# A change to a kernel

A Trainium2 kernel in Tile. Each change is traced through the code before it is run; then its result is given, and at the end why.

## The inputs

From the reference program:

~~~python
D_MODEL = 1024
BATCH = 1
SEQ = 512
DEPTH = 2
CHUNK = 64
HEAD_DIM = 128
EPS = 1e-6
N_HEADS_A = 4
A_WIDTH = N_HEADS_A * HEAD_DIM
IDX_HEADS = 8
IDX_DIM = 64
IDX_TOPK_MAX = 256
N_HEADS_B = 4
GLA_DK = 64
GLA_DV = 128
GLA_GATE_RANK = 16
GLA_TAU = 16.0
B_WIDTH = N_HEADS_B * GLA_DV
N_HEADS_C = 8
C_WIDTH = N_HEADS_C * HEAD_DIM
SB_QBLOCK = 128
ROPE_THETA = 500000.0
ROPE_FRACTION = 4
D_FF = 4 * D_MODEL
N_EVEN = (DEPTH + 1) // 2
N_ODD = DEPTH // 2
AB_SIZES = (
    A_WIDTH, A_WIDTH, A_WIDTH,
    IDX_HEADS * IDX_DIM, IDX_DIM, IDX_HEADS,
    N_HEADS_B * GLA_DK, N_HEADS_B * GLA_DK,
    B_WIDTH,
    GLA_GATE_RANK,
    B_WIDTH,
)
AB_PROJ = sum(AB_SIZES)
kernel_name = "hybrid_dsa_gla_stickbreak_encoder"
_drawn_inputs = setup_inputs
def setup_inputs(seed: int = 0) -> dict:
    key = jax.random.key(seed)
    ks = jax.random.split(key, 16)
    f32 = jnp.float32
    def w(k, shape, fan_in):
        return jax.random.normal(k, shape, f32) * fan_in ** -0.5
    def gain(k, shape):
        return 1.0 + 0.02 * jax.random.normal(k, shape, f32)
    return {
        "x": jax.random.normal(ks[0], (BATCH, SEQ, D_MODEL), f32),
        "g_mix": gain(ks[1], (DEPTH, D_MODEL)),
        "g_ffn": gain(ks[2], (DEPTH, D_MODEL)),
        "w_in_ab": w(ks[3], (N_EVEN, D_MODEL, AB_PROJ), D_MODEL),
        "gq_a": gain(ks[4], (N_EVEN, HEAD_DIM)),
        "gk_a": gain(ks[5], (N_EVEN, HEAD_DIM)),
        "w_gate_up": w(ks[6], (N_EVEN, GLA_GATE_RANK, N_HEADS_B * GLA_DK), GLA_GATE_RANK),
        "b_gate": 0.1 * jax.random.normal(ks[7], (N_EVEN, N_HEADS_B * GLA_DK), f32),
        "g_gla": gain(ks[8], (N_EVEN, GLA_DV)),
        "w_out_ab": w(ks[9], (N_EVEN, A_WIDTH + B_WIDTH, D_MODEL), A_WIDTH + B_WIDTH),
        "w_in_c": w(ks[10], (N_ODD, D_MODEL, 3 * C_WIDTH), D_MODEL),
        "gq_c": gain(ks[11], (N_ODD, HEAD_DIM)),
        "gk_c": gain(ks[12], (N_ODD, HEAD_DIM)),
        "w_out_c": w(ks[13], (N_ODD, C_WIDTH, D_MODEL), C_WIDTH),
        "w_up": w(ks[14], (DEPTH, D_MODEL, D_FF), D_MODEL),
        "w_down": w(ks[15], (DEPTH, D_FF, D_MODEL), D_FF),
    }
def setup_inputs(seed=0):
    import zlib
    import numpy as np
    out = dict(_drawn_inputs(seed))
    spreads = {}
    factors = {'gq_a': 8.0, 'gk_a': 8.0, 'b_gate': 2.892, 'g_gla': 5.989, 'gq_c': 8.0, 'gk_c': 8.0}
    for name, (base, spread) in spreads.items():
        noise = np.random.default_rng([zlib.crc32(name.encode()), seed]).standard_normal(out[name].shape)
        drawn = base * np.exp(spread * noise) if base else spread * noise
        out[name] = __import__('jax').numpy.asarray(drawn.astype(out[name].dtype))
    for name, factor in factors.items():
        out[name] = (out[name] * factor).astype(out[name].dtype)
    return out
~~~

## The kernel

This version passes the check below.

~~~python
import bisect
import math
from contextlib import ExitStack, contextmanager
import numpy as np
import concourse.bass as bass
import concourse.tile as tile
from concourse import mybir
from concourse._compat import with_exitstack
F = mybir.dt.float32
R = mybir.dt.float32r
U8 = mybir.dt.uint8
AF = mybir.ActivationFunctionType
OP = mybir.AluOpType
AX = mybir.AxisListType
P = 128
D = 1024
S = 512
NT = S // P
KT = D // P
DFF = 4 * D
EPS = 1e-6
NEG = -1.0e30
FMIN = -3.4028234663852886e38
TOPK = 128
HA = 4
IH = 8
ID = 64
HB = 4
DK = 64
HC = 8
TAU = 16.0
CHUNK = 64
THETA = 500000.0
O_QA, O_KA, O_VA, O_IQ, O_IK, O_IW, O_QB, O_KB, O_VB, O_GL, O_OG = (
    0, 512, 1024, 1536, 2048, 2112, 2120, 2376, 2632, 3144, 3160)
ROOM = {"sl": 67, "bank": 8, "raw": 3, "whi": 3, "wlo": 3}
RESERVE = {"sl": 14, "bank": 2, "raw": 0, "whi": 0, "wlo": 0}
WINDOW = {"sl": 400, "bank": 200, "raw": 0, "whi": 0, "wlo": 0}
LEVELS = [1, 2, 4, 8, 16, 32, 64, 128, 256]
def plan():
    out = []
    def tm(w, c0):
        for k in range(0, KT, 2):
            out.append(("tm", w, k, c0))
    def fm(w, c0, k0=0, nk=KT):
        out.append(("fm", w, k0, c0, nk))
    def mlp(layer):
        for half in range(2):
            for f in range(16):
                fm(("w_up", layer), (half * 16 + f) * P)
            for d in range(KT):
                for q in range(2):
                    fm(("w_down", layer), d * P, half * 16 + q * 8)
    ab = ("w_in_ab", 0)
    tm(ab, O_IQ)
    out.append(("misc",))
    fm(ab, O_QB)
    fm(ab, O_QB + P)
    fm(ab, O_KB)
    fm(ab, O_KB + P)
    tm(ab, O_VB)
    tm(ab, O_KA)
    for i in range(4):
        fm(ab, O_OG + i * P)
    tm(ab, O_QA)
    tm(ab, O_VA)
    for half in (4, 0):
        for d in range(0, KT, 2):
            out.append(("fm2", ("w_out_ab", 0), half, d * P))
    mlp(0)
    c = ("w_in_c", 0)
    fm(c, 0)
    fm(c, D)
    tm(c, 2 * D)
    for h in range(1, HC):
        if h == 4:
            tm(c, 2 * D + 512)
        fm(c, h * P)
        fm(c, D + h * P)
    for half in (0, 4):
        for d in range(0, KT, 2):
            out.append(("fm2", ("w_out_c", 0), half, d * P))
    mlp(1)
    return out
def const_tables():
    def rope(d, width):
        rot = d // 4
        half = rot // 2
        inv = np.power(np.float32(THETA), -np.arange(half, dtype=np.float32) * np.float32(2.0) / np.float32(rot)).astype(np.float32)
        ang = (np.arange(S, dtype=np.float32)[:, None] * inv[None, :]).astype(np.float32)
        c = np.cos(ang.astype(np.float64)).astype(np.float32)
        s = np.sin(ang.astype(np.float64)).astype(np.float32)
        cc = np.concatenate([c, c], 1).reshape(NT, P, rot).transpose(1, 0, 2).reshape(P, -1)
        ss = np.concatenate([-s, s], 1).reshape(NT, P, rot).transpose(1, 0, 2).reshape(P, -1)
        return cc, ss
    i = np.arange(P)
    ident = np.eye(P, dtype=np.float32)
    tri = np.where(i[None, :] >= i[:, None], NEG, 0.0).astype(np.float32)
    chunk0 = np.where((i[:, None] < CHUNK) & (i[None, :] >= CHUNK), NEG, 0.0).astype(np.float32)
    ca, sa = rope(P, 32)
    ci, si = rope(ID, 16)
    table = np.concatenate([ident, tri, chunk0, ca, sa, ci, si], 1).astype(np.float32)
    masks = []
    for m in LEVELS[:7]:
        t = np.arange(64)
        masks.append(((i[:, None] // (2 * m)) == (t[None, :] // m)) & ((i[:, None] % (2 * m)) < m))
    return np.ascontiguousarray(table), np.ascontiguousarray(np.concatenate(masks, 1).astype(np.float32))
class Program:
    LATENCY = 0.12
    def __init__(self, nc, room, reserve, window):
        self.nc, self.room, self.reserve, self.window = nc, room, reserve, window
        self.ops, self.shift = [], 0
        self.last_write, self.reads, self.users = {}, {}, {}
        self.vector, self.scalar, self.gpsimd, self.tensor, self.sync = (
            Engine(self, e) for e in ("vector", "scalar", "gpsimd", "tensor", "sync"))
    @contextmanager
    def ahead(self, n):
        self.shift += n
        yield
        self.shift -= n
    def add(self, engine, name, call, outs, ins):
        i = len(self.ops)
        deps = set()
        onames = {a.tensor.name for a in outs}
        inames = {a.tensor.name for a in ins} - onames
        for t in onames:
            deps.update(self.reads.get(t, ()))
        for t in onames | inames:
            if t in self.last_write:
                deps.add(self.last_write[t])
        for t in onames:
            self.last_write[t], self.reads[t] = i, []
        for t in inames:
            self.reads.setdefault(t, []).append(i)
        tiles = {}
        for a in outs + ins:
            tag = getattr(a.tensor, "tag", None)
            if tag is not None:
                tiles[a.tensor.name] = next((r for r in self.room if tag.startswith(r + "_")), None)
        for t in tiles:
            self.users[t] = self.users.get(t, 0) + 1
        self.ops.append(dict(engine=engine, call=call, deps=deps, tiles=tiles, prio=i - self.shift,
                             cost=self.cost(engine, name, outs, ins), dma=name == "dma_start"))
    def cost(self, engine, name, outs, ins):
        out = outs[0]
        n = max(math.prod(a.shape[1:]) for a in outs + ins)
        if name == "dma_start":
            return 0.06 if engine == "sync" else 1.0
        if engine == "tensor":
            n = max(math.prod(out.shape[1:]), 64)
            return n * (1 if ins[0].dtype == R else 2 if name == "transpose" else 4) / 2400
        psum = any(a.space == bass.MemoryType.PSUM for a in ins)
        if engine == "scalar":
            small = sum(1 for a in ins[1:] + outs[1:])
            return 0.00084 * n + (0.05 if psum else 0.09) + 0.093 * small + (4.2 if name == "silu" else 0)
        if engine == "vector":
            fast = not psum and (name in ("memset", "tensor_copy", "tensor_scalar"))
            return 0.065 + n * (0.00052 if fast else 0.00104)
        return 0.1 + n * (0.0009 if name == "memset" else 0.0023)
    def issue(self):
        ops = self.ops
        after = [[] for _ in ops]
        left = [0] * len(ops)
        for i, op in enumerate(ops):
            left[i] = len(op["deps"])
            for d in op["deps"]:
                after[d].append(i)
        est = [0.0] * len(ops)
        engines = ("tensor", "scalar", "vector", "gpsimd", "sync")
        free = {e: 0.0 for e in engines}
        avail = {e: set() for e in engines}
        for i, op in enumerate(ops):
            if not left[i]:
                avail[op["engine"]].add(i)
        places = {tag: [0.0] * n for tag, n in self.room.items()}
        users = dict(self.users)
        placed, tile_end = set(), {}
        dma_free, first, done = 0.0, 0, [False] * len(ops)
        order = []
        def need(i):
            when = est[i]
            want = {}
            for t, tag in ops[i]["tiles"].items():
                if tag is not None and t not in placed:
                    want[tag] = want.get(tag, 0) + 1
            for tag, n in want.items():
                spare = 0 if i - first < self.window[tag] else self.reserve[tag]
                if len(places[tag]) < n + spare:
                    return None
                when = max(when, places[tag][n - 1])
            return when
        for _ in ops:
            best = None
            for e in engines:
                cand = [(w, i) for w, i in ((need(i), i) for i in avail[e]) if w is not None]
                if not cand:
                    continue
                t = max(free[e], min(w for w, _ in cand))
                if best is not None and t >= best[0]:
                    continue
                _, i = min((ops[i]["prio"], i) for w, i in cand if w <= t + 1e-9)
                best = (t, e, i)
            if best is None:
                raise RuntimeError(f"no instruction can be issued; first left: {first} {ops[first]}, places {places}")
            t, e, i = best
            op = ops[i]
            avail[e].remove(i)
            done[i] = True
            order.append(i)
            free[e] = t + op["cost"]
            end = free[e]
            if op["dma"]:
                dma_free = max(dma_free, end) + 1.6
                end = dma_free + 2.0
            for tile_, tag in op["tiles"].items():
                if tag is None:
                    continue
                if tile_ not in placed:
                    placed.add(tile_)
                    places[tag].pop(0)
                tile_end[tile_] = max(tile_end.get(tile_, 0.0), end)
                users[tile_] -= 1
                if not users[tile_]:
                    bisect.insort(places[tag], tile_end[tile_] + self.LATENCY)
            for j in after[i]:
                lat = 0.0 if e == "tensor" == ops[j]["engine"] else self.LATENCY
                est[j] = max(est[j], end + lat)
                left[j] -= 1
                if not left[j]:
                    avail[ops[j]["engine"]].add(j)
            while first < len(ops) and done[first]:
                first += 1
        self.makespan = max(free.values())
        for i in order:
            ops[i]["ins"] = ops[i]["call"]()
class Engine:
    def __init__(self, program, name):
        self.program, self.name = program, name
    def __getattr__(self, what):
        fn = getattr(getattr(self.program.nc, self.name), what)
        def record(*args, **kw):
            aps = [a for a in args if hasattr(a, "tensor")]
            outs, ins = aps[:1], aps[1:]
            for k, a in kw.items():
                if hasattr(a, "tensor"):
                    (outs if k == "accum_out" else ins).append(a)
            self.program.add(self.name, what, lambda: fn(*args, **kw), outs, ins)
        return record
@with_exitstack
def body(ctx: ExitStack, tc, xT, wch, wmisc, wgu, small, table, masks, out, tap=None):
    PSUM = bass.MemoryType.PSUM
    prog = Program(tc.nc, ROOM, RESERVE, WINDOW)
    V, A, G, T, Y = prog.vector, prog.scalar, prog.gpsimd, prog.tensor, prog.sync
    const = ctx.enter_context(tc.tile_pool(name="const", bufs=1))
    wpool = ctx.enter_context(tc.tile_pool(name="wpool", bufs=3))
    slots = ctx.enter_context(tc.tile_pool(name="slots", bufs=1))
    tiny = ctx.enter_context(tc.tile_pool(name="tiny", bufs=1))
    psum = ctx.enter_context(tc.tile_pool(name="psum", bufs=1, space=PSUM))
    def sl(dt=F, shape=(P, S)):
        return slots.tile(list(shape), dt, name="sl", tag="sl", bufs=ROOM["sl"])
    def acc_bank(shape=(P, S)):
        return psum.tile(list(shape), F, name="bank", tag="bank", bufs=ROOM["bank"])
    def ps_bank(shape=(P, S)):
        return psum.tile(list(shape), F, name="bank", tag="bank", bufs=ROOM["bank"])
    def tn(w, name, bufs=2):
        return tiny.tile([P, w], F, name=name, tag=name, bufs=bufs)
    tc.nc.scalar.preload_act_table_set("natural_log_exp_and_others")
    tbl = const.tile([P, table.shape[1]], F, name="tbl")
    mkf = slots.tile([P, masks.shape[1]], F, name="sl", tag="sl", bufs=ROOM["sl"])
    mk = const.tile([P, masks.shape[1]], U8, name="mk")
    sm = const.tile([P, small.shape[1]], F, name="sm")
    wg = const.tile([16, 2 * P], F, name="wg")
    h = [const.tile([P, S], F, name=f"h{k}") for k in range(KT)]
    G.dma_start(sm, small)
    for k in range(KT):
        (G if k % 2 else A).dma_start(h[k], xT[:, k])
    G.dma_start(tbl, table)
    G.dma_start(mkf, masks)
    G.tensor_copy(mk, mkf)
    G.dma_start(wg, wgu)
    ident = tbl[:, 0:P]
    o = 3 * P
    cosA = tbl[:, o:o + 128].rearrange("p (t c) -> p t c", t=NT)
    sinA = tbl[:, o + 128:o + 256].rearrange("p (t c) -> p t c", t=NT)
    cosI = tbl[:, o + 256:o + 320].rearrange("p (t c) -> p t c", t=NT)
    sinI = tbl[:, o + 320:o + 384].rearrange("p (t c) -> p t c", t=NT)
    rc = const.tile([P, 3, P], R, name="rc")
    V.tensor_copy(rc, tbl[:, 0:3 * P].rearrange("p (a b) -> p a b", a=3))
    identR, triR, chunkR = rc[:, 0], rc[:, 1], rc[:, 2]
    ones = const.tile([P, P], F, name="ones")
    G.memset(ones, 1.0)
    eps1 = const.tile([P, 1], F, name="eps1")
    G.memset(eps1, EPS)
    ones_s = ones[:, 0:1].to_broadcast([P, S])
    g_mix = [sm[:, 8 * i:8 * i + 8] for i in range(2)]
    g_ffn = [sm[:, 16 + 8 * i:24 + 8 * i] for i in range(2)]
    b_gate, g_gla = sm[:, 32:34], sm[:, 34:35]
    gq_c, gk_c = sm[:, 35:36], sm[:, 36:37]
    gq_a, gk_a = sm[:, 37:165], sm[:, 165:293]
    def split(src, hi, lo, scale=None):
        if scale is None:
            A.activation(hi, src, AF.Copy)
            V.tensor_tensor(lo, src, hi.bitcast(F), OP.subtract)
        else:
            A.activation(hi, src, AF.Copy, scale=scale)
            V.scalar_tensor_tensor(lo, src, scale, hi.bitcast(F), OP.mult, OP.subtract)
    order = plan()
    ready = {}
    state = {"next": 0, "got": 0}
    AHEAD = 2
    def load(i):
        raw = wpool.tile([P, 1024], F, name="raw", tag="raw", bufs=ROOM["raw"])
        hi = wpool.tile([P, 1024], R, name="whi", tag="whi", bufs=ROOM["whi"])
        lo = wpool.tile([P, 1024], R, name="wlo", tag="wlo", bufs=ROOM["wlo"])
        with prog.ahead(100000):
            if order[i] == ("misc",):
                n_ = KT * 88
                Y.dma_start(raw[:, :n_], wmisc)
                split(raw[:, :n_], hi[:, :n_], lo[:, :n_])
            else:
                Y.dma_start(raw, wch[i - (i > order.index(("misc",)))])
                split(raw, hi, lo)
        ready[i] = (hi, lo)
    def weights():
        i = state["got"]
        state["got"] += 1
        while state["next"] <= min(i + AHEAD, len(order) - 1):
            load(state["next"])
            state["next"] += 1
        return ready.pop(i)
    def mm3(dst, lh, rh, first, last):
        (lhi, llo), (rhi, rlo) = lh, rh
        T.matmul(dst, lhi, rhi, start=first, stop=False, skip_group_check=True)
        T.matmul(dst, lhi, rlo, start=False, stop=False, skip_group_check=True)
        T.matmul(dst, llo, rhi, start=False, stop=last, skip_group_check=True)
    def proj_fm(act, dst, first=True, last=True):
        hi, lo = weights()
        for k in range(8):
            c = slice(k * P, k * P + P)
            mm3(dst, (hi[:, c], lo[:, c]), (act[k][0], act[k][1]), first and k == 0, last and k == 7)
    def proj_fm2(act, dsts):
        hi, lo = weights()
        for j, dst in enumerate(dsts):
            for k in range(4):
                c = slice((j * 4 + k) * P, (j * 4 + k) * P + P)
                mm3(dst, (hi[:, c], lo[:, c]), act[k], k == 0, k == 3)
    def proj_tm(n, tts):
        banks = {t: acc_bank() for t in tts}
        for kk in range(0, KT, 2):
            hi, lo = weights()
            for k in range(2):
                c = slice(k * S, k * S + S)
                nh, nl = n[kk + k]
                for t in tts:
                    ts = slice(t * P, t * P + P)
                    mm3(banks[t], (nh[:, ts], nl[:, ts]), (hi[:, c], lo[:, c]),
                        kk + k == 0, kk + k == KT - 1)
        return banks
    def norm_in(k, gain, n, acc):
        nh, nl = sl(R), sl(R)
        split(h[k], nh, nl, gain[:, k:k + 1])
        n[k] = (nh, nl)
        if k == 0:
            A.activation(acc, h[k], AF.Square)
        else:
            sq = sl()
            A.activation(sq, h[k], AF.Square)
            G.tensor_tensor(acc, acc, sq, OP.add)
    def rsqrt(v, w, mk_tile):
        y, t = mk_tile(), mk_tile()
        A.activation(y[:, :w], v, AF.Ln)
        A.activation(y[:, :w], y[:, :w], AF.Exp, scale=-0.5)
        A.activation(t[:, :w], y[:, :w], AF.Square)
        V.scalar_tensor_tensor(t[:, :w], v, -0.5, t[:, :w], OP.mult, OP.mult)
        V.scalar_tensor_tensor(y[:, :w], t[:, :w], 1.5, y[:, :w], OP.add, OP.mult)
        return y
    def mean_fm(acc):
        pb = ps_bank()
        T.matmul(pb, ones, acc, start=True, stop=True)
        v = sl()
        V.tensor_scalar(v, pb, 1.0 / D, EPS, OP.mult, OP.add)
        return v
    def mean_tm(acc):
        pb = ps_bank()
        for t in range(NT):
            T.matmul(pb[:, t:t + 1], acc[:, t * P:t * P + P], ones[:, 0:1], start=True, stop=True,
                     skip_group_check=True)
        v = tn(NT, "vt")
        V.tensor_scalar(v, pb[:, :NT], 1.0 / D, EPS, OP.mult, OP.add)
        return v
    def mlp(n, acc, nxt):
        v = mean_fm(acc)
        r2, t = sl(), sl()
        A.activation(r2, v, AF.Ln)
        A.activation(r2, r2, AF.Exp, scale=-1.0)
        V.scalar_tensor_tensor(t, v, -1.0, r2, OP.mult, OP.mult)
        V.scalar_tensor_tensor(r2, t, 2.0, r2, OP.add, OP.mult)
        for half in range(2):
            act = []
            for f in range(16):
                dst = acc_bank()
                proj_fm(n, dst)
                a = sl()
                ah, al = sl(R), sl(R)
                A.activation(a, dst, AF.Relu)
                V.tensor_tensor(a, a, a, OP.mult)
                split(a, ah, al)
                act.append((ah, al))
            for d in range(KT):
                dst = acc_bank()
                proj_fm(act[:8], dst, True, False)
                proj_fm(act[8:], dst, False, True)
                a = sl()
                V.tensor_tensor(a, dst, r2, OP.mult)
                V.tensor_tensor(h[d], h[d], a, OP.add)
                if half == 1:
                    nxt(d)
    def transpose4(dst, srcs):
        for i, s in enumerate(srcs):
            T.transpose(dst[:, i * P:i * P + P], s, ident)
    def weighted(dst, v, pT):
        for i in range(NT):
            mm3(dst[:, i * P:], v[i], pT[i], i == 0, i == NT - 1)
    def turn(p):
        res = []
        for i in range(NT):
            pt = ps_bank()
            for j in range(i, NT):
                T.transpose(pt[:, (j - i) * P:(j - i + 1) * P], p[j][:, i * P:i * P + P], ident)
            w = (NT - i) * P
            ph, pl = sl(R), sl(R)
            split(pt[:, :w], ph[:, :w], pl[:, :w])
            res.append((ph[:, :w], pl[:, :w]))
        return res
    n = {}
    acc = sl()
    for k in range(KT):
        norm_in(k, g_mix[0], n, acc)
    vt = mean_tm(acc)
    rT = rsqrt(vt, NT, lambda: tn(NT, "rt", 4))
    evT = tn(NT, "evt")
    V.tensor_scalar(evT, vt, EPS, None, OP.mult)
    vf = mean_fm(acc)
    rF = rsqrt(vf, S, sl)
    iq_ps = proj_tm(n, [1, 2, 3])
    iqs = {}
    for t in (1, 2, 3):
        iqs[t] = sl()
        A.activation(iqs[t], iq_ps[t], AF.Copy, scale=rT[:, t:t + 1])
    mhi, mlo = weights()
    mi = const.tile([P, NT, 88], F, name="mi")
    mb = acc_bank()
    for t in range(NT):
        for k in range(KT):
            c = slice(k * 88, k * 88 + 88)
            ts = slice(t * P, t * P + P)
            mm3(mb[:, t * 88:t * 88 + 88], (n[k][0][:, ts], n[k][1][:, ts]), (mhi[:, c], mlo[:, c]),
                k == 0, k == KT - 1)
    V.tensor_tensor(mi, mb[:, :4 * 88].rearrange("p (t c) -> p t c", t=NT),
                    rT[:, :, None].to_broadcast([P, NT, 88]), OP.mult)
    def rope(x4, cos, sin, shape, t1):
        V.tensor_tensor(t1, x4[:, :, ::-1, :], sin, OP.mult)
        V.tensor_tensor(x4, x4, cos, OP.mult)
        V.tensor_tensor(x4, x4, t1, OP.add)
    def tabI(tb, t):
        return tb[:, t].rearrange("p (two c) -> p two c", two=2)[:, None].to_broadcast([P, IH, 2, 8])
    rt = tiny.tile([P, NT, 2, 8], F, name="rt_ik")
    ik4 = mi[:, :, 0:16].rearrange("p t (two c) -> p t two c", two=2)
    rope(ik4, cosI.rearrange("p t (two c) -> p t two c", two=2),
         sinI.rearrange("p t (two c) -> p t two c", two=2), None, rt)
    ikd = sl()
    V.tensor_copy(ikd.rearrange("p (t two c) -> p t two c", t=NT, two=2),
                  mi[:, :, None, 0:64].to_broadcast([P, NT, 2, 64]))
    pt = ps_bank()
    transpose4(pt, [ikd[:, t * P:t * P + P] for t in range(NT)])
    kih, kil = sl(R), sl(R)
    split(pt, kih, kil)
    pt = ps_bank()
    for t in range(NT):
        T.transpose(pt[:16, t * P:t * P + P], mi[:, t, 72:88], ident)
    glT = sl()
    A.copy(glT[:16], pt[:16])
    sc = {}
    for t in (1, 2, 3):
        nk = (t + 1) * P
        q4 = iqs[t].rearrange("p (h c) -> p h c", h=IH)
        rt = tiny.tile([P, IH, 2, 8], F, name="rt_iq", bufs=2)
        rope(q4[:, :, 0:16].rearrange("p h (two c) -> p h two c", two=2), tabI(cosI, t), tabI(sinI, t), None, rt)
        qT = []
        for g in range(2):
            qs = sl(R)
            q5 = qs.rearrange("p (h two c) -> p h two c", h=4, two=2)
            A.activation(q5[:, :, 0], q4[:, 4 * g:4 * g + 4], AF.Copy)
            V.tensor_tensor(q5[:, :, 1], q4[:, 4 * g:4 * g + 4], q5[:, :, 0].bitcast(F), OP.subtract)
            pt = ps_bank()
            transpose4(pt, [qs[:, i * P:i * P + P].bitcast(F) for i in range(4)])
            qt = sl(R)
            A.activation(qt, pt, AF.Copy)
            qT.append(qt)
        sc[t] = sl()
        for hh in range(IH):
            pl = ps_bank()
            q = qT[hh // 4][:, (hh % 4) * P:(hh % 4 + 1) * P]
            T.matmul(pl[:, :nk], q, kih[:, :nk], start=True, stop=False)
            T.matmul(pl[:, :nk], q, kil[:, :nk], start=False, stop=True)
            rl = sl()
            A.activation(rl[:, :nk], pl[:, :nk], AF.Relu, scale=ID ** -0.5 * IH ** -0.5)
            w = mi[:, t, 64 + hh:65 + hh]
            if hh == 0:
                V.tensor_scalar(sc[t][:, :nk], rl[:, :nk], w, None, OP.mult)
            else:
                V.scalar_tensor_tensor(sc[t][:, :nk], rl[:, :nk], w, sc[t][:, :nk], OP.mult, OP.add)
        V.memset(sc[t][0:64, nk - 64:nk], FMIN)
    sel = {0: chunkR}
    for t in (1, 2, 3):
        nk = (t + 1) * P
        wk = sl()
        src = sc[t]
        for r in range(TOPK // 8):
            m8 = tn(8, "m8", 4)
            V.max(m8, src[:, :nk])
            V.match_replace(wk[:, :nk], m8, src[:, :nk], FMIN)
            src = wk
        V.tensor_tensor(wk[:, :nk], sc[t][:, :nk], wk[:, :nk], OP.not_equal)
        sl_t = sl(R)
        V.tensor_scalar(sl_t[:, :nk], wk[:, :nk], 1.0, -NEG, OP.subtract, OP.mult)
        sel[t] = sl_t[:, :nk]
    qb, kb = [], []
    for dst, sc_ in ((qb, DK ** -0.5), (kb, 1.0)):
        for p in range(2):
            bank = acc_bank()
            proj_fm(n, bank)
            x = sl()
            V.scalar_tensor_tensor(x, bank, sc_, rF, OP.mult, OP.mult)
            dst.append(x)
    lf, lg = [], []
    for p in range(2):
        pg = ps_bank()
        T.matmul(pg, wg[:, p * P:p * P + P], glT[:16], start=True, stop=True)
        g1, g2 = sl(), sl()
        V.tensor_scalar(g1, pg, b_gate[:, p:p + 1], None, OP.add)
        A.activation(g2, g1, AF.Abs)
        A.activation(g2, g2, AF.Exp, scale=-1.0)
        A.activation(g2, g2, AF.Ln, bias=1.0)
        f1 = sl()
        V.scalar_tensor_tensor(f1, g1, 0.0, g2, OP.min, OP.subtract)
        lf.append(f1)
        z = sl()
        G.memset(z, 0.0)
        lg.append(z)
    vb_ps = proj_tm(n, range(NT))
    vb = {}
    for t in range(NT):
        vh, vl = sl(R), sl(R)
        split(vb_ps[t], vh, vl, rT[:, t:t + 1])
        vb[t] = (vh, vl)
    att, offd = [], []
    for p in range(2):
        a = [sl(), sl()]
        att.append(a)
        for e in range(2):
            pd = ps_bank()
            rows = slice(e * 64, e * 64 + 64)
            for t in range(NT):
                ts = slice(t * P, t * P + P)
                T.matmul(pd[:, ts], kb[p][rows, ts], qb[p][rows, ts], start=True, stop=True, skip_group_check=True)
            V.tensor_tensor(a[e].rearrange("p (t c) -> p t c", t=NT), pd.rearrange("p (t c) -> p t c", t=NT),
                            ident[:, None, :].to_broadcast([P, NT, P]), OP.mult)
    kl = [[sl() for _ in range(2)] for p in range(2)]
    for p in range(2):
        for b in range(2):
            G.memset(kl[p][b], 0.0)
    off128, off256 = {}, {}
    for li, m in enumerate(LEVELS):
        nb = 256 // m
        for p in range(2):
            v2 = lambda x: x.rearrange("p (b two m) -> p b two m", two=2, m=m)
            c2 = lambda x: x.rearrange("p (b m) -> p b m", m=m)
            F2, G2, Q2, K2 = v2(lf[p]), v2(lg[p]), v2(qb[p]), v2(kb[p])
            e = sl()
            A.activation(c2(e[:, 0:256]), F2[:, :, 1], AF.Exp, scale=1.0 / TAU)
            A.activation(c2(e[:, 256:512]), G2[:, :, 0], AF.Exp, scale=1.0 / TAU)
            ql = sl()
            V.tensor_tensor(c2(ql[:, 0:256]), Q2[:, :, 1], c2(e[:, 0:256]), OP.mult)
            kx = kl[p][li % 2]
            V.tensor_tensor(v2(kx)[:, :, 0], K2[:, :, 0], c2(e[:, 256:512]), OP.mult)
            if m < 256:
                V.tensor_tensor(G2[:, :, 0], G2[:, :, 0], F2[:, :, 1, m - 1:m].to_broadcast([P, nb, m]), OP.add)
                V.tensor_tensor(F2[:, :, 1], F2[:, :, 1], F2[:, :, 0, m - 1:m].to_broadcast([P, nb, m]), OP.add)
            if m <= 64:
                for hh in range(2):
                    rows = slice(hh * 64, hh * 64 + 64)
                    pl = ps_bank()
                    for t in range(NT):
                        T.matmul(pl[:, t * 64:t * 64 + 64], kx[rows, t * P:t * P + P], ql[rows, t * 64:t * 64 + 64],
                                 start=True, stop=True, skip_group_check=True)
                    nbt = 64 // m
                    dst = att[p][hh].rearrange("p (t b two m) -> p t b two m", t=NT, two=2, m=m)[:, :, :, 1]
                    msk = mk[:, li * 64:li * 64 + 64].rearrange("p (b m) -> p b m", m=m)[:, None].to_broadcast([P, NT, nbt, m])
                    V.copy_predicated(dst, msk, pl[:, 0:256].rearrange("p (t b m) -> p t b m", t=NT, m=m))
            elif m == 128:
                for hh in range(2):
                    rows = slice(hh * 64, hh * 64 + 64)
                    pl = ps_bank()
                    for i, t in enumerate((0, 2)):
                        T.matmul(pl[:, i * P:i * P + P], kx[rows, t * P:t * P + P], ql[rows, i * P:i * P + P],
                                 start=True, stop=True, skip_group_check=True)
                    ah, al = sl(R), sl(R)
                    split(pl[:, 0:256], ah[:, 0:256], al[:, 0:256])
                    off128[p, hh] = (ah, al)
            else:
                for hh in range(2):
                    rows = slice(hh * 64, hh * 64 + 64)
                    pl = ps_bank()
                    for i in range(2):
                        T.matmul(pl[:, i * 256:i * 256 + 256], kx[rows, i * P:i * P + P], ql[rows, 0:256],
                                 start=True, stop=True, skip_group_check=True)
                    ah, al = sl(R), sl(R)
                    split(pl, ah, al)
                    off256[p, hh] = (ah, al)
    def qk_heads(gain):
        banks = proj_tm(n, range(NT))
        ssq = tn(NT * HA, "ssq")
        raw, res = {}, {}
        for t in range(NT):
            raw[t] = sl()
            sq = sl()
            A.activation(raw[t], banks[t], AF.Copy)
            A.activation(sq, banks[t], AF.Square)
            V.tensor_reduce(ssq[:, t * HA:t * HA + HA], sq.rearrange("p (h c) -> p h c", h=HA), AX.X, OP.add)
        v = tn(NT * HA, "vqk")
        V.scalar_tensor_tensor(v.rearrange("p (t h) -> p t h", t=NT), ssq.rearrange("p (t h) -> p t h", t=NT), 1.0 / P,
                               evT[:, :, None].to_broadcast([P, NT, HA]), OP.mult, OP.add)
        rho = rsqrt(v, NT * HA, lambda: tn(NT * HA, "rho", 4))
        for t in range(NT):
            x = sl()
            for hh in range(HA):
                c = slice(hh * P, hh * P + P)
                V.scalar_tensor_tensor(x[:, c], raw[t][:, c], rho[:, t * HA + hh:t * HA + hh + 1], gain, OP.mult, OP.mult)
            x4 = x.rearrange("p (h c) -> p h c", h=HA)[:, :, 0:32].rearrange("p h (two c) -> p h two c", two=2)
            tab = lambda tb: tb[:, t].rearrange("p (two c) -> p two c", two=2)[:, None].to_broadcast([P, HA, 2, 16])
            r1 = tiny.tile([P, HA, 2, 16], F, name="rt_a", bufs=2)
            rope(x4, tab(cosA), tab(sinA), None, r1)
            res[t] = x
        fmh = []
        for hh in range(HA):
            pt = ps_bank()
            transpose4(pt, [res[t][:, hh * P:hh * P + P] for t in range(NT)])
            xh, xl = sl(R), sl(R)
            split(pt, xh, xl)
            fmh.append((xh, xl))
        return fmh
    kT = qk_heads(gk_a)
    og = const.tile([P, HB, S], F, name="og")
    for i in range(HB):
        bank = acc_bank()
        proj_fm(n, bank)
        V.tensor_tensor(og[:, i], bank, rF, OP.mult)
    def silu():
        ins = tc.nc.scalar.activation(og, og, AF.Silu)
        tc.nc.scalar.preload_act_table_set("natural_log_exp_and_others")
        return ins
    prog.add("scalar", "silu", silu, [og], [og])
    oT = {}
    for p in range(2):
        for hh in range(2):
            head = 2 * p + hh
            ah, al = sl(R), sl(R)
            split(att[p][hh], ah, al)
            bank = acc_bank()
            segs = [(i, i * P, P, (ah[:, i * P:i * P + P], al[:, i * P:i * P + P])) for i in range(NT)]
            x128, x256 = off128[p, hh], off256[p, hh]
            segs.append((0, P, P, (x128[0][:, 0:P], x128[1][:, 0:P])))
            segs.append((2, 3 * P, P, (x128[0][:, P:2 * P], x128[1][:, P:2 * P])))
            segs.append((0, 2 * P, 2 * P, (x256[0][:, 0:256], x256[1][:, 0:256])))
            segs.append((1, 2 * P, 2 * P, (x256[0][:, 256:512], x256[1][:, 256:512])))
            segs.sort(key=lambda z: z[0])
            c = slice(head * P, head * P + P)
            for si, (i, t0, w, a2) in enumerate(segs):
                mm3(bank[:, t0:t0 + w], (vb[i][0][:, c], vb[i][1][:, c]), a2, si == 0, si == len(segs) - 1)
            os_, sq = sl(), sl()
            A.activation(os_, bank, AF.Copy)
            A.activation(sq, bank, AF.Square)
            pb = ps_bank()
            T.matmul(pb, ones, sq, start=True, stop=True)
            A.activation(sq, pb, AF.Ln, scale=1.0 / P, bias=eps1)
            A.activation(sq, sq, AF.Exp, scale=-0.5)
            V.scalar_tensor_tensor(os_, os_, g_gla, sq, OP.mult, OP.mult)
            V.tensor_tensor(os_, os_, og[:, head], OP.mult)
            oh, ol = sl(R), sl(R)
            split(os_, oh, ol)
            oT[HA + head] = (oh, ol)
    qT = qk_heads(gq_a)
    va_ps = proj_tm(n, range(NT))
    va = {}
    for t in range(NT):
        vh, vl = sl(R), sl(R)
        split(va_ps[t], vh, vl, rT[:, t:t + 1])
        va[t] = (vh, vl)
    scale = P ** -0.5
    for hh in range(HA):
        pr = {}
        for t in range(NT):
            nk = (t + 1) * P
            ts = slice(t * P, t * P + P)
            z = ps_bank()
            zz = z[:, :nk]
            mm3(zz, (qT[hh][0][:, ts], qT[hh][1][:, ts]), (kT[hh][0][:, :nk], kT[hh][1][:, :nk]), True, False)
            T.matmul(zz, identR, sel[t], start=False, stop=True, skip_group_check=True)
            mx, den = tn(1, "mx", 4), tn(1, "den", 4)
            V.tensor_reduce(mx, zz, AX.X, OP.max)
            V.tensor_scalar(mx, mx, -scale, None, OP.mult)
            e = sl()
            A.activation(e[:, :nk], zz, AF.Exp, scale=scale, bias=mx, accum_out=den)
            V.reciprocal(den, den)
            V.tensor_scalar(e[:, :nk], e[:, :nk], den, None, OP.mult)
            pr[t] = e
        pT = turn(pr)
        bank = acc_bank()
        c = slice(hh * P, hh * P + P)
        weighted(bank, {i: (va[i][0][:, c], va[i][1][:, c]) for i in range(NT)}, pT)
        oh, ol = sl(R), sl(R)
        split(bank, oh, ol)
        oT[hh] = (oh, ol)
    def out_proj(oT, halves, gain):
        n, acc = {}, sl()
        for hi_, half in enumerate(halves):
            for d in range(0, KT, 2):
                banks = [acc_bank(), acc_bank()]
                proj_fm2([oT[half + k] for k in range(4)], banks)
                for j in range(2):
                    V.tensor_tensor(h[d + j], h[d + j], banks[j], OP.add)
                    if hi_ == 1:
                        norm_in(d + j, gain, n, acc)
        return n, acc
    n2, acc2 = out_proj(oT, (4, 0), g_ffn[0])
    n1, acc1 = {}, sl()
    mlp(n2, acc2, lambda d: norm_in(d, g_mix[1], n1, acc1))
    n = n1
    vt = mean_tm(acc1)
    rT = rsqrt(vt, NT, lambda: tn(NT, "rt", 4))
    evF = mean_fm(acc1)
    V.tensor_scalar(evF, evF, EPS, None, OP.mult)
    def qk_c(gain, extra):
        bank = acc_bank()
        proj_fm(n, bank)
        x, sq = sl(), sl()
        A.activation(x, bank, AF.Copy, scale=extra)
        A.activation(sq, bank, AF.Square)
        pb = ps_bank()
        T.matmul(pb, ones, sq, start=True, stop=True)
        v = sl()
        V.scalar_tensor_tensor(v, pb, 1.0 / P, evF, OP.mult, OP.add)
        rho = rsqrt(v, S, sl)
        V.scalar_tensor_tensor(x, x, gain, rho, OP.mult, OP.mult)
        xh, xl = sl(R), sl(R)
        split(x, xh, xl)
        return xh, xl
    oT = {}
    v = {}
    def v_c(grp):
        banks = proj_tm(n, range(NT))
        for t in range(NT):
            vh, vl = sl(R), sl(R)
            split(banks[t], vh, vl, rT[:, t:t + 1])
            v[grp, t] = (vh, vl)
    def stick(hh, q, k):
        pr = {}
        for t in range(NT):
            nk = (t + 1) * P
            ts = slice(t * P, t * P + P)
            z = ps_bank()
            zz = z[:, :nk]
            mm3(zz, (q[0][:, ts], q[1][:, ts]), (k[0][:, :nk], k[1][:, :nk]), True, False)
            T.matmul(z[:, ts], identR, triR, start=False, stop=True, skip_group_check=True)
            a, b = sl(), sl()
            a, b = a[:, :nk], b[:, :nk]
            A.activation(a, zz, AF.Abs)
            A.activation(a, a, AF.Exp, scale=-1.0)
            A.activation(a, a, AF.Ln, bias=1.0)
            V.scalar_tensor_tensor(a, zz, 0.0, a, OP.max, OP.add)
            V.tensor_tensor_scan(b[:, ::-1], ones_s[:, :nk], a[:, ::-1], 0.0, OP.mult, OP.add)
            V.tensor_tensor(b, zz, b, OP.subtract)
            A.activation(b, b, AF.Exp)
            pr[t] = b
        pT = turn(pr)
        bank = acc_bank()
        c = slice((hh % 4) * P, (hh % 4 + 1) * P)
        weighted(bank, {i: (v[hh // 4, i][0][:, c], v[hh // 4, i][1][:, c]) for i in range(NT)}, pT)
        oh, ol = sl(R), sl(R)
        split(bank, oh, ol)
        oT[hh] = (oh, ol)
    for hh in range(HC):
        if hh == 4:
            v_c(1)
        q = qk_c(gq_c, P ** -0.5)
        k = qk_c(gk_c, 1.0)
        if hh == 0:
            v_c(0)
        stick(hh, q, k)
    n2, acc2 = out_proj(oT, (0, 4), g_ffn[1])
    mlp(n2, acc2, lambda d: Y.dma_start(out[:, d], h[d]))
    ctx.enter_context(tc.manual_schedule())
    prog.issue()
    if tap is not None:
        tap(prog)
def lay_out(inputs):
    f = {k: np.asarray(v) for k, v in inputs.items()}
    blocks = []
    for item in plan():
        if item == ("misc",):
            continue
        w = f[item[1][0]][item[1][1]]
        if item[0] == "tm":
            _, _, k, c0 = item
            b = w[k * P:(k + 2) * P, c0:c0 + 512].reshape(2, P, 512).transpose(1, 0, 2)
        elif item[0] == "fm":
            _, _, k0, c0, nk = item
            b = w[k0 * P:(k0 + nk) * P, c0:c0 + P].reshape(nk, P, P).transpose(1, 0, 2)
        else:
            _, _, k0, c0 = item
            b = w[k0 * P:(k0 + 4) * P, c0:c0 + 2 * P].reshape(4, P, 2, P).transpose(1, 2, 0, 3)
        blocks.append(b.reshape(P, 1024))
    wab = f["w_in_ab"][0]
    misc = np.concatenate([wab[:, O_IK:O_IK + 72], wab[:, O_GL:O_GL + 16]], 1)
    col = lambda v: v.reshape(-1, P).T
    small = np.concatenate(
        [col(f["g_mix"][0]), col(f["g_mix"][1]), col(f["g_ffn"][0]), col(f["g_ffn"][1]), col(f["b_gate"][0]),
         col(f["g_gla"][0]), col(f["gq_c"][0]), col(f["gk_c"][0]),
         np.broadcast_to(f["gq_a"][0], (P, P)), np.broadcast_to(f["gk_a"][0], (P, P))], 1)
    table, masks = const_tables()
    arrays = {
        "xT": f["x"][0].T.reshape(KT, P, S).transpose(1, 0, 2),
        "wch": np.stack(blocks),
        "wmisc": misc.reshape(KT, P, 88).transpose(1, 0, 2).reshape(P, KT * 88),
        "wgu": f["w_gate_up"][0],
        "small": small,
        "table": table,
        "masks": masks,
    }
    return {k: np.ascontiguousarray(v) for k, v in arrays.items()}
def kernel(**inputs):
    import concourse.bacc as bacc
    from concourse.bass_utils import run_bass_kernel_spmd
    arrays = lay_out(inputs)
    nc = bacc.Bacc("TRN2", target_bir_lowering=False, num_devices=1)
    aps = {k: nc.dram_tensor(k, a.shape, mybir.dt.from_np(a.dtype), kind="ExternalInput").ap()
           for k, a in arrays.items()}
    res = nc.dram_tensor("out_0_dram", (P, KT, S), F, kind="ExternalOutput").ap()
    with tile.TileContext(nc) as tc:
        body(tc, aps["xT"], aps["wch"], aps["wmisc"], aps["wgu"], aps["small"], aps["table"], aps["masks"], res)
    r = run_bass_kernel_spmd(nc, [arrays], core_ids=[0])
    got = r.results[0]["out_0_dram"]
    return np.ascontiguousarray(got.transpose(2, 1, 0).reshape(1, S, D))
~~~

## The check

Each version is built for the chip and then run in the instruction-level simulator with its race detector on. The run must end, and the outputs must be finite and agree with the reference within bounds. A version can fail by a data race, a semaphore race, a deadlock, NaN or inf, wrong values, a read of memory that it has not written, or a refusal by the build. The simulator fills memory that was never written with NaN and refuses most reads of bytes that still belong to an earlier tile. Tile gives a tile its slot at its first write; tiles of one tag take their slots in the order in which the code first writes them, while other ready work may be reordered; a deadlock over slots is found when the kernel is built.

## Change 1, to the kernel above

~~~diff
--- before.py
+++ after.py
@@ -34,8 +34,9 @@
 O_QA, O_KA, O_VA, O_IQ, O_IK, O_IW, O_QB, O_KB, O_VB, O_GL, O_OG = (
     0, 512, 1024, 1536, 2048, 2112, 2120, 2376, 2632, 3144, 3160)
 ROOM = {"sl": 67, "bank": 8, "raw": 3, "whi": 3, "wlo": 3}
-RESERVE = {"sl": 14, "bank": 2, "raw": 0, "whi": 0, "wlo": 0}
-WINDOW = {"sl": 400, "bank": 200, "raw": 0, "whi": 0, "wlo": 0}
+RESERVE = {"sl": 14, "bank": 2}
+WINDOW = {"sl": 400, "bank": 200}
+EVAC = 1000
 LEVELS = [1, 2, 4, 8, 16, 32, 64, 128, 256]
 def plan():
     out = []
@@ -107,8 +108,9 @@
     return np.ascontiguousarray(table), np.ascontiguousarray(np.concatenate(masks, 1).astype(np.float32))
 class Program:
     LATENCY = 0.12
-    def __init__(self, nc, room, reserve, window):
-        self.nc, self.room, self.reserve, self.window = nc, room, reserve, window
+    def __init__(self, nc, reserve, window):
+        self.nc, self.reserve, self.window = nc, reserve, window
+        self.room = {}
         self.ops, self.shift = [], 0
         self.last_write, self.reads, self.users = {}, {}, {}
         self.vector, self.scalar, self.gpsimd, self.tensor, self.sync = (
@@ -136,10 +138,13 @@
         for a in outs + ins:
             tag = getattr(a.tensor, "tag", None)
             if tag is not None:
-                tiles[a.tensor.name] = next((r for r in self.room if tag.startswith(r + "_")), None)
+                tiles[a.tensor.name] = tag
+                self.room[tag] = a.tensor.tag_meta.bufs
         for t in tiles:
             self.users[t] = self.users.get(t, 0) + 1
-        self.ops.append(dict(engine=engine, call=call, deps=deps, tiles=tiles, prio=i - self.shift,
+        frees = engine in ("vector", "scalar") and any(a.space == bass.MemoryType.PSUM for a in ins)
+        self.ops.append(dict(engine=engine, call=call, deps=deps, tiles=tiles,
+                             prio=i - self.shift - (EVAC if frees else 0),
                              cost=self.cost(engine, name, outs, ins), dma=name == "dma_start"))
     def cost(self, engine, name, outs, ins):
         out = outs[0]
@@ -147,8 +152,8 @@
         if name == "dma_start":
             return 0.06 if engine == "sync" else 1.0
         if engine == "tensor":
-            n = max(math.prod(out.shape[1:]), 64)
-            return n * (1 if ins[0].dtype == R else 2 if name == "transpose" else 4) / 2400
+            n = math.prod(out.shape[1:])
+            return max(n * (1 if ins[0].dtype == R else 2 if name == "transpose" else 4) / 2400, 0.107)
         psum = any(a.space == bass.MemoryType.PSUM for a in ins)
         if engine == "scalar":
             small = sum(1 for a in ins[1:] + outs[1:])
@@ -181,10 +186,11 @@
             when = est[i]
             want = {}
             for t, tag in ops[i]["tiles"].items():
-                if tag is not None and t not in placed:
+                if t not in placed:
                     want[tag] = want.get(tag, 0) + 1
             for tag, n in want.items():
-                spare = 0 if i - first < self.window[tag] else self.reserve[tag]
+                kind = tag.split("_")[0]
+                spare = self.reserve.get(kind, 0) if i - first >= self.window.get(kind, 0) else 0
                 if len(places[tag]) < n + spare:
                     return None
                 when = max(when, places[tag][n - 1])
@@ -213,8 +219,6 @@
                 dma_free = max(dma_free, end) + 1.6
                 end = dma_free + 2.0
             for tile_, tag in op["tiles"].items():
-                if tag is None:
-                    continue
                 if tile_ not in placed:
                     placed.add(tile_)
                     places[tag].pop(0)
@@ -249,7 +253,7 @@
 @with_exitstack
 def body(ctx: ExitStack, tc, xT, wch, wmisc, wgu, small, table, masks, out, tap=None):
     PSUM = bass.MemoryType.PSUM
-    prog = Program(tc.nc, ROOM, RESERVE, WINDOW)
+    prog = Program(tc.nc, RESERVE, WINDOW)
     V, A, G, T, Y = prog.vector, prog.scalar, prog.gpsimd, prog.tensor, prog.sync
     const = ctx.enter_context(tc.tile_pool(name="const", bufs=1))
     wpool = ctx.enter_context(tc.tile_pool(name="wpool", bufs=3))
~~~

### Trace

**Step 1. The diff by hunk.**
- Constants: `RESERVE` and `WINDOW` lose their zero entries for `raw`, `whi`, `wlo`. `EVAC = 1000` is new.
- `Program.__init__`: `room` starts empty and is filled while recording.
- `add`: every tagged tile is recorded with its own tag, and `room[tag]` comes from `tag_meta.bufs`. Vector and scalar instructions that read PSUM get `prio` lowered by 1000.
- `cost`: tensor cost gets a floor of 0.107 instead of a 64-column floor.
- `need`: the `None` test goes; `spare` is looked up by `tag.split("_")[0]`.
- The issue loop: the `None` skip goes.
- `body`: `Program(tc.nc, RESERVE, WINDOW)`.
No tile shape, `bufs`, instruction operand or semaphore changes. Only the order that `issue` emits can change.

**Step 2. Do the lookups still hit the intended pools?** The old test `tag.startswith(r + "_")` matched `sl`, `bank`, `raw`, `whi` and `wlo`, so a stored tag begins with its name and an underscore. `split("_")[0]` gives `sl`, `bank`, `raw` for these. `rt_ik`, `rt_iq`, `rt_a` give `rt`, which is in neither table, so the spare is `reserve.get("rt", 0)` = 0. For `raw`, `i - first >= 0` may hold, but the reserve is 0, the old value. A constant `h3` yields `h3` or similar, also 0. The lookups keep the two real reserves: `sl` 14 beyond 400 instructions, `bank` 2 beyond 200.

**Step 3. Are the names defined?** `EVAC` is at module level. `self.room` is read only in `issue` (`places = {tag: [0.0] * n ...}`), after all recording. `ROOM` still exists for `sl()` and `acc_bank()`. `tag_meta.bufs` belongs to the builder's tile object; its definition is not printed, and the verdict does not rest on guessing it absent. `a.space` is now also read for `A.dma_start(h[k], xT[:, k])`, a DRAM source, where the DMA branch of `cost` used to return first. The same attribute is used on the inputs of scalar, vector and gpsimd compute; the DRAM case is a small unseen point.

**Step 4. Constant tiles with one slot.** `tbl`, `mk`, `sm`, `wg`, `h0..h7`, `rc`, `ones`, `eps1`, `mi`, `og` now have a place each. First writer of `ones` is `G.memset(ones, 1.0)`: places [0.0], need 1, pop, placed. Later users find it in `placed` and want nothing. `mkf` shares tag `sl` with 67 places, as before. No second tile wants a constant's tag.

**Step 5. Small rotating tiles: can the new accounting starve?**
- `vt` has 2 slots and 2 calls of `mean_tm`. `rt` has 4 slots and two `rsqrt` calls of two tiles. `rho` has 4 slots, two calls of two. `ssq` and `vqk` have 2 and 2. None ever reuses a slot.
- `rt_iq` has 2 slots for 3 tiles. Its first writer is the multiply into `t1`; the last reader is the add into `x4`. Between them nothing takes a new tile, so a slot always comes back.
- `rt_a` has 2 for 8 and the same closed chain.
- `m8` has 4 slots for 48 tiles. Each t is a serial chain through `wk`: `V.max`, then `match_replace`. At most three chains hold one `m8` each while waiting for `wk`'s `sl` slot; a fourth stays free.
Can these cause a shortage? Not by themselves.

**Step 6. `mx` and `den`, 4 slots, 16 tiles each.** `mx` is written by the reduce, then the `Exp` activation needs a new `e` and a new `den`. Question: could four later blocks hold all `mx` while an earlier block needs one? Four t=0 blocks can run early because `sel[0]` is `chunkR` and needs no top-k. Holding all four requires their `e` to be refused. A head is roughly 100 recorded instructions, so when `first` reaches head 0's t=1, head 3's t=0 block lies about 300 away, under 400, and its `e` needs no spare. It then stalls only if all 67 `sl` places are taken. `den` is freed by `reciprocal` and the scale, which take no tile. This leaves a dependence on `sl` pressure, examined next.

**Step 7. Does `EVAC` empty `sl`?** Evacuations such as `split(vb_ps[t], vh, vl, ...)` take two places and now win over older vector and scalar work. They can run only when their bank was filled, and there are 8 banks with 2 held back for distances of 200 or more. Beyond 400, 14 spare `sl` places are still required; `i - first` uses the recorded index, not `prio`, so the 1000 does not widen that window.
Live counts in recorded order: at level 256, p=0: `n` 16, `rF` 1, `sel` 3, `vb` 8, `att` 4, `qb`/`kb`/`lf`/`lg`/`kl` 12, `off128` 8, `off256` 4, `e` and `ql` 2 = 58. MLP up phase: 16 + `r2` 1 + 32 + about 1 `a` = 50. MLP down, second half: 32 + 1 + 16 + `acc`, `sq`, `a` = 52. Against 67 the recorded order has 9 or more places to spare at these points. The exact greedy order cannot be formed by hand, so exhaustion inside the 400 window is a possibility, not a finding; no line forces it.

**Step 8. Does the new order keep dependences?** `left[i]` still counts all `deps`; `avail` receives an instruction only when every predecessor has been issued. A bank read depends on `last_write`, which is the final matmul of its chain, since each `mm3` writes the same tensor and chains to the one before. A later write depends on all `reads`. So `prio` cannot place an evacuation in the middle of an accumulation. Per-bank order of `start=True` matmuls is unchanged, so the clearing of written-bits is too; the Trainium skill's PSUM page says a start clears a bank's bits, which would matter if groups interleaved, and the chain forbids it.

**Step 9. Slot reuse.** A place returns only when `users[tile_]` is 0, meaning every access has been issued, and `pop(0)` follows `len(places) >= n`. The emitted list is therefore one global order where each first write comes after all uses of an earlier occupant. Engines draining such an order cannot wait in a cycle. This accounting now covers small tiles the old one ignored, which removes a hazard.

**Step 10. `cost` and the activation tables.** The floor 0.107 changes simulated times only. `silu` reads `og`, an SBUF tile, so it gets no bonus; it restores the exp/log table set in the same call, wherever it is issued. Numbers stay the same, as each chain keeps its order.

**Step 11. Weighing.** No certain fault appears. The riskiest new access is an early evacuation writing `sl` tiles; the line that closes it is `if len(places[tag]) < n + spare: return None` with the unchanged window and reserve. What remains is a slot dead end in the greedy loop, raised at build, and the unseen `tag_meta`. The forecast is a pass.

Verdict before the run: it passes the check (chance of passing: 80 in 100).

### Result

The version passed the check.

## Why change 1 passed

A near version deadlocked:

~~~text
DeadlockException: Deadlock detected!
Tile raw_752 (needed by I-4161, InstDMACopy from kernel.py::250) is waiting for a slot of tag 'raw' (without tag= or offset=, a tile's tag is its name) of pool 'wpool' (bufs=3); all of that tag's slots are held by raw_737, raw_742, raw_747.
Tile mx_637 (needed by I-3884, InstTensorReduce from kernel.py::250) is waiting for a slot of tag 'mx' (without tag= or offset=, a tile's tag is its name) of pool 'tiny' (bufs=4); all of that tag's slots are held by mx_606, mx_610, mx_614, mx_618.
[cut]
~~~

From that version to this one (the hunks that bear on the fault; 2 others are left out):

~~~diff
--- before.py
+++ after.py
@@ -109,6 +109,7 @@
 class Program:
     LATENCY = 0.12
-    def __init__(self, nc, room, reserve, window):
-        self.nc, self.room, self.reserve, self.window = nc, room, reserve, window
+    def __init__(self, nc, reserve, window):
+        self.nc, self.reserve, self.window = nc, reserve, window
+        self.room = {}
         self.ops, self.shift = [], 0
         self.last_write, self.reads, self.users = {}, {}, {}
@@ -138,5 +139,6 @@
             tag = getattr(a.tensor, "tag", None)
             if tag is not None:
-                tiles[a.tensor.name] = next((r for r in self.room if tag.startswith(r + "_")), None)
+                tiles[a.tensor.name] = tag
+                self.room[tag] = a.tensor.tag_meta.bufs
         for t in tiles:
             self.users[t] = self.users.get(t, 0) + 1
@@ -185,8 +187,9 @@
             want = {}
             for t, tag in ops[i]["tiles"].items():
-                if tag is not None and t not in placed:
+                if t not in placed:
                     want[tag] = want.get(tag, 0) + 1
             for tag, n in want.items():
-                spare = 0 if i - first < self.window[tag] else self.reserve[tag]
+                kind = tag.split("_")[0]
+                spare = self.reserve.get(kind, 0) if i - first >= self.window.get(kind, 0) else 0
                 if len(places[tag]) < n + spare:
                     return None
@@ -217,6 +220,4 @@
                 end = dma_free + 2.0
             for tile_, tag in op["tiles"].items():
-                if tag is None:
-                    continue
                 if tile_ not in placed:
                     placed.add(tile_)
~~~

The weak place is `mx`, which has 4 slots. `V.tensor_reduce(mx, zz, AX.X, OP.max)` reads PSUM, so `EVAC` lowers its `prio` by 1000. The next vector instruction on that tile, `V.tensor_scalar(mx, mx, -scale, None, OP.mult)`, reads SBUF and gets no bonus. Reduces of later blocks can therefore be emitted ahead of older scalings.

In the near version the tag `mx` matched nothing in `room`, so it was stored as `None` and skipped by `need`. A fifth reduce could be emitted while four `mx` tiles still had users to come. The message shows this: `mx_637`, wanted by an `InstTensorReduce`, waits on `mx_606`, `mx_610`, `mx_614`, `mx_618`. Likely their scalings stood behind that reduce on the same queue. The `raw_752` wait is likely a consequence.

Here `tiles[a.tensor.name] = tag` and `self.room[tag] = a.tensor.tag_meta.bufs` count every tag. `if len(places[tag]) < n + spare: return None` then holds the reduce back until an occupant's last user has been emitted. That rule comes from the code; the message confirms what its absence costs.

The kernel before change 1 also left `mx` uncounted, but had no bonus, so older scalings likely went first.

On a chip. No chip run of this version is shown, and a pass in the simulator leaves that open.

The trace in hindsight. Step 9 decided it: a place returns only at zero users, now for small tiles too. Step 6 tested `mx` but never set the bonus on its reduce against the unboosted scaling; step 11 named `sl` tiles as riskiest.

False counts:
- Step 6, "roughly 100 recorded instructions": 36 + 18 + 12 + 2 = 68, so "about 300 away" is 3·68 − 9 = 195.
- Step 7, "= 58": `kl[0][1]` and `kl[1][1]` are dead after level 128, no `off256` exists when `e` and `ql` are written, and `lf[0]` and `lg[0]` are dead when `ql` is written, giving 51 at `e` and 50 at `ql`.
- Step 7, MLP down "= 52": `a` is dead before `norm_in`, and the 32 `act` tiles are dead before the `norm_in` of the last `d` writes the last two of the 16. The most is at `d` = 6: 32 + 1 + 14 + `acc` and `sq` = 49.
- Step 10, "changes simulated times only": `issue` picks by these times, so the floor can also change the emitted order, as step 1 allows.

Each error leaves its conclusion standing. The pass settles the doubts over `tag_meta`, `a.space` on DRAM (step 3, unprinted) and `sl` exhaustion (step 7).

To carry over. When a hand-written issue order gives some instructions a priority bonus, check every rotating tag that a boosted instruction writes first and whose release has to wait for an unboosted one. Counting that tag's slots too rules out a slot cycle; uncounted, a tag with more tiles than slots has nothing in `need` that keeps the order safe.
